# A change to a kernel

A Trainium2 kernel in raw Bass. Each change is traced through the code before it is run; then its result is given, and at the end why.

## The inputs

From the reference program:

~~~python
D_MODEL = 2048
BATCH = 1
SEQ = 256
DEPTH = 1
HEAD_DIM = 128
N_MIX_HEADS = D_MODEL // HEAD_DIM
NSA_HEADS = N_MIX_HEADS // 2
NSA_KV_GROUPS = 2
NSA_HPG = NSA_HEADS // NSA_KV_GROUPS
NSA_CMP_STRIDE = 16
NSA_CMP_LEN = 2 * NSA_CMP_STRIDE
NSA_SEL_BLOCK = 64
NSA_TOPN = 16
NSA_WINDOW = 512
NSA_FORCE_BONUS = 1.0e4
MOBA_HEADS = N_MIX_HEADS - NSA_HEADS
MOBA_BLOCK = 256
MOBA_TOPK = 3
Q_BLK = 64
MEM_LEN = 256
XA_HEADS = 4
XA_DIM = 128
PEER_HEADS = 8
PEER_NKEYS = 128
PEER_NEXPERTS = PEER_NKEYS * PEER_NKEYS
PEER_QDIM = 256
PEER_TOPK = 16
PEER_TOK_BLK = 128
DN_ALPHA = (2 * DEPTH) ** 0.25
DN_BETA = (8 * DEPTH) ** -0.25
LN_EPS = 1e-5
NSA_Q_COLS = NSA_HEADS * HEAD_DIM
NSA_KV_COLS = NSA_KV_GROUPS * HEAD_DIM
NSA_GATE_COLS = NSA_HEADS * 3
MOBA_COLS = MOBA_HEADS * HEAD_DIM
IN_SPLITS = [NSA_Q_COLS] + [NSA_KV_COLS] * 6 + [NSA_GATE_COLS] + [MOBA_COLS] * 3
IN_COLS = sum(IN_SPLITS)
kernel_name = 'nsa_moba_peer_deepnorm_hybrid'
def setup_inputs(seed: int = 0) -> dict:
    key = jax.random.key(seed)
    ks = jax.random.split(key, 24)
    nrm = lambda k, shape, s: jax.random.normal(k, shape, jnp.float32) * s
    L = DEPTH
    return {
        'x': nrm(ks[0], (BATCH, SEQ, D_MODEL), 1.0),
        'mem': nrm(ks[1], (BATCH, MEM_LEN, D_MODEL), 1.0),
        'w_in': nrm(ks[2], (L, D_MODEL, IN_COLS), D_MODEL ** -0.5),
        'cmp_pe_k': nrm(ks[3], (L, NSA_CMP_LEN, HEAD_DIM), 0.1),
        'cmp_w1_k': nrm(ks[4], (L, NSA_CMP_LEN, HEAD_DIM, HEAD_DIM), (NSA_CMP_LEN * HEAD_DIM) ** -0.5),
        'cmp_w2_k': nrm(ks[5], (L, HEAD_DIM, HEAD_DIM), HEAD_DIM ** -0.5),
        'cmp_pe_v': nrm(ks[6], (L, NSA_CMP_LEN, HEAD_DIM), 0.1),
        'cmp_w1_v': nrm(ks[7], (L, NSA_CMP_LEN, HEAD_DIM, HEAD_DIM), (NSA_CMP_LEN * HEAD_DIM) ** -0.5),
        'cmp_w2_v': nrm(ks[8], (L, HEAD_DIM, HEAD_DIM), HEAD_DIM ** -0.5),
        'w_out': nrm(ks[9], (L, NSA_Q_COLS + MOBA_COLS, D_MODEL), DN_BETA * (NSA_Q_COLS + MOBA_COLS) ** -0.5),
        'ln1_g': 1.0 + nrm(ks[10], (L, D_MODEL), 0.01),
        'ln1_b': nrm(ks[11], (L, D_MODEL), 0.01),
        'xa_wq': nrm(ks[12], (L, D_MODEL, XA_HEADS * XA_DIM), D_MODEL ** -0.5),
        'xa_wkv': nrm(ks[13], (L, D_MODEL, 2 * XA_HEADS * XA_DIM), D_MODEL ** -0.5),
        'xa_wo': nrm(ks[14], (L, XA_HEADS * XA_DIM, D_MODEL), DN_BETA * (XA_HEADS * XA_DIM) ** -0.5),
        'ln2_g': 1.0 + nrm(ks[15], (L, D_MODEL), 0.01),
        'ln2_b': nrm(ks[16], (L, D_MODEL), 0.01),
        'peer_wq': nrm(ks[17], (L, D_MODEL, PEER_HEADS * PEER_QDIM), D_MODEL ** -0.5),
        'peer_subkeys': nrm(ks[18], (L, PEER_HEADS, 2, PEER_NKEYS, PEER_QDIM // 2), (PEER_QDIM // 2) ** -0.5),
        'peer_u': nrm(ks[19], (L, PEER_NEXPERTS, D_MODEL), D_MODEL ** -0.5),
        'peer_v': nrm(ks[20], (L, PEER_NEXPERTS, D_MODEL), DN_BETA),
        'ln3_g': 1.0 + nrm(ks[21], (L, D_MODEL), 0.01),
        'ln3_b': nrm(ks[22], (L, D_MODEL), 0.01),
    }
def setup_inputs(seed=0):
    import zlib
    import numpy as np
    out = dict(_drawn_inputs(seed))
    spreads = {}
    factors = {'cmp_pe_k': 7.832, 'ln3_g': 5.529, 'ln3_b': 5.651}
    for name, (base, spread) in spreads.items():
        noise = np.random.default_rng([zlib.crc32(name.encode()), seed]).standard_normal(out[name].shape)
        drawn = base * np.exp(spread * noise) if base else spread * noise
        out[name] = __import__('jax').numpy.asarray(drawn.astype(out[name].dtype))
    for name, factor in factors.items():
        out[name] = (out[name] * factor).astype(out[name].dtype)
    return out
~~~

## The kernel

This version passes the check below. Parts that the changes do not touch are left out, as marked.

~~~python
from contextlib import ExitStack
import concourse.bass as bass
from concourse import mybir
F32 = mybir.dt.float32
F32R = mybir.dt.float32r
U32 = mybir.dt.uint32
ALU = mybir.AluOpType
ACT = mybir.ActivationFunctionType
AX_X = mybir.AxisListType.X
P = 128
T = 256
TT = T // P
D = 2048
KO = D // P
NQ = D // 512
HD = 128
NSA_H, MOBA_H, GROUPS = 8, 8, 2
CMP_STRIDE, CMP_LEN = 16, 32
N_CMP = T // CMP_STRIDE - 1
XA_H = 4
PEER_H, NKEYS, TOPK = 8, 128, 16
SCALE = float(HD) ** -0.5
ALPHA = 2.0 ** 0.25
EPS = 1e-5
MASKED = -1.0e30
TAKEN = -3.0e38
SLOPES = [2.0 ** (-(i + 1) / 2.0) for i in range(16)]
S_KC = 0
S_W1K = 8
S_NQ = 10
S_W1V = 18
S_GATE = 20
S_V = 21
S_MQK = 33
S_WOUT = 49
S_XK = 65
S_XV = 69
S_XQ = 73
S_XO = 77
S_PQ = 81
EARLY_G = 5
S_U0 = 97
S_V0 = S_U0 + 8 * EARLY_G
S_PEER = S_V0 + 8 * EARLY_G
GROUPS_P = 16
LATE_G = GROUPS_P - EARLY_G
PER_G = 16
N_SLOTS = S_PEER + LATE_G * PER_G
N_EARLY = 8 * EARLY_G
R = 4
AHEAD = R - 1
RP = 8
RV = 4
RH = 3
ND = 192
NS = T - ND
PAIRS = PEER_H * TOPK
GATHERS = PAIRS * NS // P
BUFS = 3
N_NQ, N_GATE, N_MQK, N_XK, N_XQ, N_PQ, N_U = 8, 16, 17, 33, 37, 41, 57
B_KS, B_KW, B_NQ, B_MQ = 0, 2, 4, 12
A_X = 4
A_MIX = A_X + 4
A_MEM = A_MIX + 4
A_H1 = A_MEM + 8
A_XO = A_H1 + XA_H
A_H2 = A_XO + 8
UNITS = 24
DEEP = 3
QUAD = 4
STAGE_T = 16
SQ = STAGE_T // QUAD
N_STAGE = ND // STAGE_T
QUADS = ND // QUAD
WHILE_LOADING = 4
CHOICE_S = 8 * EARLY_G - QUADS // 4 - WHILE_LOADING
GELU_G = 8
IN_G, IN_LOADING, IN_V0, IN_LATE = 6, 2, 16, 10
IN_LATE_U = 7
class Steps:
    def __init__(self, eng, sem):
        self.eng, self.sem, self.n = eng, sem, 0
    def done(self, ins):
        ins.then_inc(self.sem, 1)
        self.n += 1
    def settle(self):
        self.eng.wait_ge(self.sem, self.n)
def build(nc, a):
    with ExitStack() as ctx:
        def sb(name, shape, dt=F32, c=ctx):
            return c.enter_context(nc.sbuf_tensor(name, shape, dt))
        def sem(name):
            return ctx.enter_context(nc.semaphore(name))
        bank = [ctx.enter_context(nc.psum_tensor(f"bank{i}", [P, 512], F32)) for i in range(8)]
        with ExitStack() as c0:
            ring_raw = sb("ring_raw", [P, R, 2048], c=c0)
            ring_hi = sb("ring_hi", [P, R, 2048], F32R, c0)
            ring_lo = sb("ring_lo", [P, R, 2048], F32R, c0)
            actT_hi = sb("actT_hi", [P, KO, T], F32R, c0)
            actT_lo = sb("actT_lo", [P, KO, T], F32R, c0)
        with ExitStack() as c0:
            sb("below_split", [P, RV, 2048], c=c0)
            split_a = sb("split_a", [P, RH - 1, 2, 2048], F32R, c0)
            late_raw = sb("late_raw", [P, RP - RV, 2048], c=c0)
            gb3 = sb("gb3", [P, 2, D], c=c0)
        experts = sb("experts", [P, RP, 2048])
        early = sb("early", [P, 32, T])
        rows = sb("rows", [P, BUFS, D])
        hrow = sb("hrow", [P, D])
        ident = sb("ident", [P, P])
        stats = sb("stats", [P, TT, NQ, 6])
        mv2 = sb("mv2", [P, TT, 2])
        rstd = sb("rstd", [P, TT])
        with ExitStack() as c0:
            act_raw = sb("act_raw", [P, KO, T], c=c0)
        with ExitStack() as c0:
            CW = T + 16
            cmpT = sb("cmpT", [P, 4, CW], F32, c0)
            blocks_hl = sb("blocks_hl", [P, CMP_LEN, 2, 32], F32R, c0)
            hidT = sb("hidT", [P, 2, 32], F32, c0)
            hpart = sb("hpart", [P, 2, 32], F32, c0)
            pe_raw = sb("pe_raw", [P, 2, CMP_LEN], F32, c0)
            w2 = sb("w2", [P, 2, P], F32, c0)
        with ExitStack() as c0:
            heads = sb("heads", [P, KO, T], c=c0)
        hres = sb("hres", [P, TT, D])
        with ExitStack() as c1:
            qkT = sb("qkT", [P, 28, T], c=c1)
            vN = sb("vN", [P, TT, 1536], c=c1)
            dist = sb("dist", [P, 384], c=c1)
            distc = sb("distc", [P, TT, NSA_H, 16], c=c1)
            maskc = sb("maskc", [P, TT, NSA_H, 16], c=c1)
            pT = sb("pT", [P, 2, 384], c=c1)
            zc = sb("zc", [P, TT, NSA_H, 16], c=c1)
            pc = sb("pc", [P, TT, NSA_H, 16], c=c1)
            pcT = sb("pcT", [P, T], c=c1)
# ... lines 137 to 143 left out
            rr = sb("rr", [P, DEEP, 2], c=c1)
            with ExitStack() as c2:
                blocks = sb("blocks", [P, CMP_LEN, 32], c=c2)
            with ExitStack() as c2:
                hid_m = sb("hid_m", [P, NSA_H, P], F32, c2)
            with ExitStack() as c2:
                z = sb("z", [P, DEEP, 384], c=c2)
            gateT = pcT
        with ExitStack() as c1:
            gb = sb("gb", [P, 2, D], c=c1)
            mem_raw = sb("mem_raw", [P, KO, T], c=c1)
# ... lines 155 to 197 left out
        SQUARES = [P, PEER_H, TOPK, TOPK]
        def early_chunk(k):
            flat = early[:].rearrange("p c t -> p (c t)")
            return flat[:, k * ND:(k + 1) * ND]
        def raw_slot(n):
            if n < N_EARLY:
                return experts[:, n % RP, :], x_part[n % RP], n // RP + 1
            if n < 2 * N_EARLY:
                m = n - N_EARLY
                return experts[:, m % RV, :], x_part[m % RV], N_EARLY // RP + m // RV + 1
            k = n - 2 * N_EARLY
            if k % RP < RV:
                return experts[:, k % RP, :], x_part[k % RP], N_EARLY // RP + N_EARLY // RV + k // RP + 1
            return late_raw[:, k % RP - RV, :], late_part[k % RP - RV], k // RP + 1
        def v_slot(m):
            return N_EARLY + m if m < N_EARLY else 2 * N_EARLY + PER_G * ((m - N_EARLY) // 8) + 8 + (m - N_EARLY) % 8
        def v_split(m):
            slot = split_b[:] if m % RH == 0 else split_a[:, m % RH - 1]
            return slot[:, 0, :], slot[:, 1, :]
        cand = pq[:, 0:8, :].rearrange("p h (i j) -> p h i j", i=TOPK)
        hot = pq[:, 8:16, :].rearrange("p h (i j) -> p h i j", i=TOPK)
        landed = [sem(f"landed{r}") for r in range(R)]
        hi_ready = sem("hi_ready")
        lo_ready = sem("lo_ready")
        slots_done = sem("slots_done")
        tb_out = sem("tb_out")
        blocks_ready = sem("blocks_ready")
        blocks_hi = sem("blocks_hi")
        blocks_lo = sem("blocks_lo")
        hid_part = sem("hid_part")
        hid_sum = sem("hid_sum")
        gate_psum = sem("gate_psum")
        act_nb = sem("act_nb")
        dve_nb = sem("dve_nb")
        x_landed = [sem(f"x_landed{i}") for i in range(4)]
        const_landed = sem("const_landed")
        mem_landed = sem("mem_landed")
        res_landed = sem("res_landed")
        gb_landed = sem("gb_landed")
        subk_landed = sem("subk_landed")
        act_hi = sem("act_hi")
        act_lo = sem("act_lo")
        pool_step = sem("pool_step")
        consts = sem("consts")
        dve_step = sem("dve_step")
        act_step = sem("act_step")
        gate_exp = sem("gate_exp")
        gate_ready = sem("gate_ready")
        head_out = sem("head_out")
        hid_ready = sem("hid_ready")
        hidm_ready = sem("hidm_ready")
        kc_psum = sem("kc_psum")
# ... lines 250 to 308 left out
        gpair_landed = sem("gpair_landed")
        row_landed = [sem(f"row_landed{i}") for i in range(BUFS)]
        row_used = sem("row_used")
        wpair_gelu = sem("wpair_gelu")
        wpair_ready = sem("wpair_ready")
        back_ready = sem("back_ready")
        stored = sem("stored")
        gdram = nc.dram_tensor("gate_matrix", (P, N_STAGE, P, STAGE_T), F32, kind="Internal").ap()
        block = ctx.enter_context(nc.Block())
        @block.sync
        def _(sp):
            for s in range(R):
                k = slice(4 * s, 4 * s + 4)
                sp.dma_start(act_raw[:, k, :], a["xT"][:, k, :]).then_inc(x_landed[s], 16)
                sp.dma_start(ring_raw[:, s, :], a["stream"][s]).then_inc(landed[s], 16)
            rounds = (S_U0 - R) // R
            with sp.Fori(0, rounds) as i:
                for r in range(R):
                    sp.wait_ge(lo_ready, i * R + (r + 1))
                    sp.dma_start(ring_raw[:, r, :], a["stream"][i * R + (R + r)]).then_inc(landed[r], 16)
            for s in range(R + rounds * R, S_U0):
                sp.wait_ge(lo_ready, s - R + 1)
                sp.dma_start(ring_raw[:, s % R, :], a["stream"][s]).then_inc(landed[s % R], 16)
            sp.wait_ge(lo_ready, S_U0)
            for x in range(RP):
                if x == R:
                    sp.wait_ge(slots_done, S_U0)
                sp.dma_start(experts[:, x, :], a["stream"][S_U0 + x]).then_inc(x_part[x], 16)
            for n in range(RP, N_SLOTS - S_U0):
                m, k = n - N_EARLY, n - 2 * N_EARLY
                if m < RV:
                    sp.wait_ge(u_done, n - RP + 1 if m < 0 else N_EARLY - RP + RV * (RP // RV - 2) + m + 1)
                elif k < RV:
                    sp.wait_ge(v_lo, m - RV + 1)
                elif k < RP:
                    sp.wait_ge(wt_ready, N_EARLY)
                else:
                    g, i = (k - RP) // PER_G, (k - RP) % PER_G
                    if i < 8:
                        sp.wait_ge(u_done, N_EARLY + 8 * g + i + 1)
                    else:
                        sp.wait_ge(v_lo, N_EARLY + 8 * g + i - 8 + 1)
                tile, landing, _ = raw_slot(n)
                sp.dma_start(tile, a["stream"][S_U0 + n]).then_inc(landing, 16)
            for j in range(NQ):
                sp.wait_ge(ln_ready, 16 + 2 * (j + 1))
                cols = slice(j * 512, (j + 1) * 512)
                sp.dma_start(a["out"].rearrange("(t p) d -> p t d", p=P)[:, :, cols], hres[:, :, cols]).then_inc(stored, 16)
            sp.wait_ge(stored, 16 * NQ)
        @block.gpsimd
        def _(pool):
            st = Steps(pool, pool_step)
            st.done(pool.memset(ident[:], 0.0))
            st.done(pool.iota(dist[:, 0:P], [[1, P]], base=0, channel_multiplier=-1, allow_small_or_imprecise_dtypes=True))
            st.done(pool.iota(dist[:, P:384], [[1, T]], base=-P, channel_multiplier=-1, allow_small_or_imprecise_dtypes=True))
            st.done(pool.iota(distc[:], [[-P, TT], [0, NSA_H], [CMP_STRIDE, 16]], base=CMP_LEN - 1, channel_multiplier=-1,
# ... lines 365 to 396 left out
            pool.dma_start(subk[:], a["subkT"]).then_inc(subk_landed, 16)
            pool.iota(iota_row[:], [[1, P]], base=0, channel_multiplier=0, allow_small_or_imprecise_dtypes=True).then_inc(consts, 1)
            pool.wait_ge(slots_done, S_U0)
            for half in range(2):
                pool.dma_start(hrow[half * NS:(half + 1) * NS, :], hres[NS:P, 1, :]).then_inc(hrow_landed, 16)
# ... lines 402 to 422 left out
        def _(pe):
            PASSES = ((0, 0), (0, 1), (1, 0))
            ring = (ring_hi, ring_lo)
            act = (actT_hi, actT_lo)
            def block_slot(s, n, lap=None, fresh=None, tiles=(0, KO)):
                if tiles[0] == 0:
                    pe.wait_ge(lo_ready, s + 1 if lap is None else lap + (s + 1))
                for k in range(*tiles):
                    if fresh and k % 4 == 0:
                        pe.wait_ge(act_lo, fresh[k // 4])
                    for i, (w, x) in enumerate(PASSES):
                        last = pe.matmul(bank[n % 2][:, 0:T], ring[w][:, s % R, k * P:(k + 1) * P], act[x][:, k, :],
                                         start=(k == 0 and i == 0), stop=(k == KO - 1 and i == 2))
                if tiles[1] == KO:
                    last.then_inc(slots_done, 1)
            def row_slot(s, q, nq, outs, fresh=None):
                r = s % R
                pe.wait_ge(lo_ready, s + 1)
                if fresh:
                    pe.wait_ge(act_lo, fresh)
                for t in range(TT):
                    for j in range(4):
                        k = 4 * q + j
                        for n, (x, w) in enumerate(PASSES):
                            last = pe.matmul(outs[t][:, :], act[x][:, k, t * P:(t + 1) * P],
                                             ring[w][:, r, j * 512:(j + 1) * 512],
                                             start=(q == 0 and j == 0 and n == 0),
                                             stop=(q == nq - 1 and j == 3 and n == 2))
                last.then_inc(slots_done, 1)
            def pair(m):
                return bank[2 + 2 * (m % 2)], bank[3 + 2 * (m % 2)]
            for n in range(8):
                if n >= 2:
                    pe.wait_ge(tb_out, n - 1)
                block_slot(S_KC + n, n, fresh=(1, 2, 3, 4) if n == 0 else None)
            def compress(kv):
                out = bank[6 + kv]
                pe.wait_ge(blocks_lo, kv + 1)
                for half in range(2):
                    s = (S_W1K, S_W1V)[kv] + half
                    pe.wait_ge(lo_ready, s + 1)
                    for j in range(16):
                        l = 16 * half + j
                        w = [ring[i][:, s % R, j * P:(j + 1) * P] for i in range(2)]
                        pe.matmul(out[:, 0:64], w[0], blocks_hl[:, l].rearrange("p c n -> p (c n)"), start=(l == 0),
                                  stop=(l == CMP_LEN - 1), skip_group_check=True)
                        last = pe.matmul(out[:, 0:32], w[1], blocks_hl[:, l, 0, :], start=False, stop=(l == CMP_LEN - 1),
                                         skip_group_check=True)
                    last.then_inc(slots_done, 1)
            compress(0)
            for b in range(NSA_H):
                pe.wait_ge(tb_out, N_NQ + b - 1)
                block_slot(S_NQ + b, N_NQ + b)
            pe.wait_ge(const_landed, 32)
            pe.wait_ge(hid_ready, 1)
            pe.matmul(bank[6][:, 128:160], w2[:, 0, :], hidT[:, 0, :], start=True, stop=True).then_inc(kc_psum, 1)
            compress(1)
            pe.wait_ge(tb_out, N_GATE - 1)
            block_slot(S_GATE, N_GATE)
            for q in range(4):
                row_slot(S_V + q, q, 4, pair(0))
            pe.wait_ge(tb_out, N_GATE + 1)
            pe.wait_ge(hid_ready, 2)
            for t in range(TT):
                last = pe.transpose(bank[7][:, t * P:(t + 1) * P], gateT[:, t * P:(t + 1) * P], ident[:])
            last.then_inc(gate_psum, 1)
            pe.wait_ge(kc_ready, 1)
            for t in range(TT):
                for h in range(NSA_H):
                    g = h // (NSA_H // GROUPS)
                    c = (t * NSA_H + h) * 16
                    last = pe.matmul(bank[6][:, c:c + 16], qkT[:, B_NQ + h, t * P:(t + 1) * P], kcT[:, 16 * g:16 * g + 16],
                                     start=True, stop=True)
            last.then_inc(sc_psum, 1)
            for q in range(4):
# ... lines 498 to 513 left out
            def scores(u):
                qb, kb, _, _ = units[u]
                out = bank[4 + u % 2]
                pe.matmul(out[:, 0:P], qkT[:, qb, 0:P], qkT[:, kb, 0:P], start=True, stop=True)
                pe.matmul(out[:, P:384], qkT[:, qb, P:T], qkT[:, kb, :], start=True, stop=True).then_inc(s_ready, 1)
            def turn(u):
                pe.wait_ge(p_ready, 2 * (u + 1))
                if u >= 2:
                    pe.wait_ge(pt_out, u - 1)
                for i in range(3):
                    last = pe.transpose(bank[6 + u % 2][:, i * P:(i + 1) * P], z[:, u % DEEP, i * P:(i + 1) * P], ident[:])
                last.then_inc(pt_done, 1)
            def weigh(u):
# ... lines 527 to 538 left out
                pe.matmul(out[:, P:T], vN[:, 1, vcol:vcol + P], pT[:, u % 2, T:384], start=False, stop=True,
                          skip_group_check=True).then_inc(pv_done, 1)
            done = 0
            def moba_blocks(upto):
                nonlocal done
                while done < min(upto, 2 * MOBA_H):
                    pe.wait_ge(tb_out, N_MQK + done - 1)
                    block_slot(S_MQK + done, N_MQK + done)
                    done += 1
# ... lines 548 to 576 left out
            def turn_residual(kq, banks, ready):
                pe.wait_ge(ln_ready, ready)
                for t in range(TT):
                    for i in range(4):
                        k = 4 * kq + i
                        last = pe.transpose(bank[banks[t]][:, i * P:(i + 1) * P], hres[:, t, k * P:(k + 1) * P], ident[:])
                    last.then_inc(ht_done, 1)
# ... lines 584 to 639 left out
            def early_slot(k, tiles=(0, KO)):
                if tiles[0] == 0:
                    pe.wait_ge(tb_out, N_U + k - 1)
                    pe.wait_ge(x_part[k % RP], 16 * (k // RP + 1))
                for ko in range(*tiles):
                    last = pe.matmul(bank[(N_U + k) % 2][:, 0:ND], experts[:, k % RP, ko * P:(ko + 1) * P], h2T[:, ko, :],
                                     start=(ko == 0), stop=(ko == KO - 1))
                if tiles[1] == KO:
                    last.then_inc(u_done, 1)
# ... lines 649 to 668 left out
            def split_products(c, hi, lo, banks, first, final):
                both, small = banks
                pe.matmul(both[:, :], w_split[:, c, 0:P], hi, start=first, stop=False, skip_group_check=True)
                pe.matmul(both[:, :], w_split[:, c, 2 * P:3 * P], hi, start=False, stop=False, skip_group_check=True)
                pe.matmul(small[:, :], w_split[:, c, P:2 * P], hi, start=first, stop=False, skip_group_check=True)
                pe.matmul(both[:, :], w_split[:, c, 0:P], lo, start=False, stop=final, skip_group_check=True)
                return pe.matmul(small[0:ND - P, :], w_split[:, c, P:ND], lo, start=False, stop=final, skip_group_check=True)
# ... lines 676 to 691 left out
            def folded(j):
                pe.wait_ge(v_out, 4 + 2 * (NQ * (LATE_G - 1) + j + 1))
                if j >= 2:
                    pe.wait_ge(dve_nb, 16 + j - 1)
                cols = slice(j * 512, (j + 1) * 512)
                pe.matmul(bank[6 + j % 2][:, :], fold[:, 0:P], accC[:, cols], start=True, stop=False)
                pe.matmul(bank[6 + j % 2][:, :], fold[:, NS:NS + P], hrow[:, cols], start=False, stop=True).then_inc(back_ready, 1)
            for g in range(LATE_G):
                for i in range(8):
# ... lines 701 to 721 left out
                            c = 4 * half + c4
                            if j == 0:
                                pe.wait_ge(w_ready, N_EARLY + 8 * g + c + 1)
                            cols = slice(c4 * 512, (c4 + 1) * 512)
                            last = split_products(c, hi[:, cols], lo[:, cols], pair(j), c == 0, c == 7)
                        last.then_inc(v_used, 1)
                    if g == LATE_G - 1 and j:
                        if j == 1:
                            pe.wait_ge(row_used, 2 * GATHERS)
                        folded(j - 1)
            folded(NQ - 1)
        @block.scalar
        def _(act):
            st = Steps(act, act_step)
            def high(s, lap=None):
                r, laps = s % R, 16 * (s // R + 1)
                act.wait_ge(landed[r], laps if lap is None else lap * (16 // R) + laps)
                if lap is not None:
                    act.wait_ge(slots_done, lap + (s - AHEAD))
                elif s >= R:
                    act.wait_ge(slots_done, s - AHEAD)
                act.copy(ring_hi[:, r, :], ring_raw[:, r, :]).then_inc(hi_ready, 1)
            def deviation(n):
                act.wait_ge(var_ready, n)
                act.activation(rstd[:], rstd[:], ACT.Sqrt).then_inc(rstd_ready, 1)
            def rows_out(s, m, dst):
                act.wait_ge(slots_done, s + 1)
                for t in range(TT):
                    act.copy(dst(t), bank[2 + 2 * (m % 2) + t][:, :]).then_inc(act_nb, 1)
            def block_out(s, n, dst, scale=None, lap=None):
                act.wait_ge(slots_done, s + 1 if lap is None else lap + (s + 1))
                if scale is None:
                    ins = act.copy(dst, bank[n % 2][:, 0:T])
                else:
                    ins = act.mul(dst, bank[n % 2][:, 0:T], scale)
                ins.then_inc(tb_out, 1)
            for k in range(4):
                q = slice(4 * k, 4 * k + 4)
                act.wait_ge(x_landed[k], 16)
                act.copy(actT_hi[:, q, :], act_raw[:, q, :]).then_inc(act_hi, 1)
                if k < AHEAD:
                    high(k)
            for n in range(8):
                high(n + AHEAD)
                if n == 0:
                    act.wait_ge(act_lo, A_X)
                block_out(n, n, cmpT[:, n, 0:T] if n < 4 else qkT[:, n - 4, :])
            def blocks_high(kv):
                act.wait_ge(blocks_ready, kv + 1)
                act.copy(blocks_hl[:, :, 0, :], blocks[:]).then_inc(blocks_hi, 1)
            def hidden(kv):
                act.wait_ge(slots_done, (S_W1K, S_W1V)[kv] + 2)
                act.copy(hpart[:, kv, :], bank[6 + kv][:, 32:64]).then_inc(hid_part, 1)
                act.wait_ge(hid_sum, kv + 1)
                act.activation(hidT[:, kv, :], hpart[:, kv, :], ACT.Gelu_apprx_tanh).then_inc(hid_ready, 1)
            blocks_high(0)
            for s in range(S_W1K, S_NQ):
                high(s + AHEAD)
            hidden(0)
            blocks_high(1)
            for b in range(NSA_H):
                high(S_NQ + b + AHEAD)
                block_out(S_NQ + b, N_NQ + b, qkT[:, B_NQ + b, :], SCALE)
            act.wait_ge(kc_psum, 1)
            act.copy(kcT[:], bank[6][:, 128:160]).then_inc(kc_ready, 1)
            for s in range(S_W1V, S_GATE):
                high(s + AHEAD)
            hidden(1)
            high(S_GATE + AHEAD)
            block_out(S_GATE, N_GATE, gateT[:])
            for s in range(S_V, S_MQK):
                high(s + AHEAD)
                if s == S_V + 4:
                    act.wait_ge(gate_psum, 1)
                    act.activation(gates[:].rearrange("p t h b -> p t (h b)"),
# ... lines 797 to 804 left out
            for b in range(2):
                act.wait_ge(vc_psum, b + 1)
                act.copy(vcm[:, 4 * b:4 * b + 4, :].rearrange("p h d -> p (h d)"), bank[4 + b][:, :]).then_inc(vc_ready, 1)
            act.wait_ge(pct_psum, 1)
            act.copy(pcT[:], bank[7][:, 0:T]).then_inc(pct_ready, 1)
            units = causal_units()
            def exponentials(u):
                act.wait_ge(nm_ready, u + 1)
                for t, (c0, c1) in enumerate(((0, P), (P, 384))):
                    act.activation(z[:, u % DEEP, c0:c1], z[:, u % DEEP, c0:c1], ACT.Exp, bias=nm[:, u % DEEP, t:t + 1],
                                   accum_out=rs[:, u % DEEP, t:t + 1]).then_inc(e_done, 1)
            def turned_out(u):
                act.wait_ge(pt_done, u + 1)
                if u >= 2:
                    act.wait_ge(pv_done, u - 1)
                act.copy(pT[:, u % 2, :], bank[6 + u % 2][:, 0:384]).then_inc(pt_out, 1)
            def out_of_bank(u):
                h, i, kind = units[u][2], u // 3, u % 3
                if kind:
                    act.wait_ge(pv_done, u + 1)
                    act.copy(heads[:, h, :], bank[3 if kind == 2 else 2][:, 0:T]).then_inc(head_out, 1)
            done = 0
            def moba_blocks(upto):
                nonlocal done
                while done < min(upto, 2 * MOBA_H):
                    high(S_MQK + done + AHEAD)
                    block_out(S_MQK + done, N_MQK + done, qkT[:, B_MQ + done, :], SCALE if done % 2 == 0 else None)
                    done += 1
            moba_blocks(2)
            exponentials(0)
            for u in range(UNITS + 2):
# ... lines 836 to 841 left out
                if u < UNITS:
                    moba_blocks(3 + (2 * u + 2) // 3)
            act.wait_ge(slots_done, S_WOUT)
            for k in range(4):
                q = slice(4 * k, 4 * k + 4)
                act.wait_ge(head_out, 16)
                act.copy(actT_hi[:, q, :], heads[:, q, :]).then_inc(act_hi, 1)
            for s in range(S_WOUT, S_XK):
                high(s + AHEAD)
                if s >= S_XK - 4:
                    k = s - (S_XK - 4)
                    q = slice(4 * k, 4 * k + 4)
                    act.wait_ge(mem_landed, 16)
                    act.wait_ge(slots_done, s + 1)
                    act.copy(actT_hi[:, q, :], mem_raw[:, q, :]).then_inc(act_hi, 1)
            high(S_XK + AHEAD)
            deviation(1)
# ... lines 859 to 862 left out
            def residual_high(kq, first):
                for t in range(TT):
                    act.wait_ge(ht_done, first + 2 * kq + t + 1)
                    act.copy(actT_hi[:, 4 * kq:4 * kq + 4, t * P:(t + 1) * P],
                             bank[HT_BANKS[kq % 2][t]][:].rearrange("p (k t) -> p k t", k=4)).then_inc(act_hi, 1)
            for q in range(4):
                high(S_XV + q + AHEAD)
                act.wait_ge(slots_done, S_XV + q + 1)
                residual_high(q, 0)
            rows_out(S_XV + 3, 7, lambda t: xv[:, t, :])
# ... lines 873 to 880 left out
            for h in range(XA_H):
                act.wait_ge(xt_done, h + 1)
                if h >= 2:
                    act.wait_ge(xo_done, h - 1)
                act.copy(xpT[:, h % 2, :], bank[6 + h % 2][:, :]).then_inc(xt_out, 1)
                act.wait_ge(xo_done, h + 1)
                act.copy(actT_hi[:, h, :], bank[h % 2][:, 0:T]).then_inc(act_hi, 1)
            for j in range(NQ):
                high(S_XO + j + AHEAD)
            deviation(2)
            act.wait_ge(slots_done, S_PQ)
            for q in range(4):
                for t, n in ((0, P), (1, ND - P)):
                    act.wait_ge(ht_done, 8 + 2 * q + t + 1)
                    turned = bank[HT_BANKS[q % 2][t]][:].rearrange("p (k t) -> p k t", k=4)
                    act.copy(actT_hi[:, 4 * q:4 * q + 4, t * P:(t + 1) * P], turned).then_inc(act_hi, 1)
                    act.copy(h2T[:, 4 * q:4 * q + 4, t * P:t * P + n], turned[:, :, 0:n]).then_inc(h2_ready, 1)
            for b in range(16):
                if b + AHEAD < 16:
# ... lines 900 to 902 left out
            for i in range(4):
                act.copy(sc[:, 4 * i:4 * i + 4, :].rearrange("p b k -> p (b k)"), bank[i][:, :]).then_inc(key_out, 1)
            def early_activation(k):
                act.wait_ge(u_done, k + 1)
                act.activation(early_chunk(k), bank[(N_U + k) % 2][:, 0:ND], ACT.Gelu_apprx_tanh).then_inc(tb_out, 1)
            for k in range(CHOICE_S):
                early_activation(k)
# ... lines 910 to 931 left out
            def load_gates(q):
                if q >= 2:
                    act.wait_ge(wt_ready, 4 * (q - 1))
                act.dma_start(gbuf[:, q % 2], gdram[:, :, 4 * q:4 * q + 4, :]).then_inc(g_landed[q % 2], 16)
            def v_high(m):
                tile, landing, count = raw_slot(v_slot(m))
                act.wait_ge(landing, 16 * count)
                if m >= RH:
                    act.wait_ge(v_used, m - RH + 1)
                elif m:
                    act.wait_ge(u_done, N_EARLY - 4 + 2 * m)
                act.copy(v_split(m)[0], tile).then_inc(v_hi, 1)
            def w_high(c):
                act.wait_ge(wt_ready, c + 1)
                if c >= 8:
                    act.wait_ge(v_used, c - 7 if c < N_EARLY else c - c % 8)
                act.copy(w_split[:, c % 8, 0:ND], wt[:, c % 2, :]).then_inc(w_hi, 1)
                if c % 4 == 3 and c // 4 + 2 < 4 * 8:
                    load_gates(c // 4 + 2)
# ... lines 951 to 967 left out
            for n, j in enumerate(V0_LAST):
                if n < NQ - 1:
                    act.wait_ge(v_bank, n + 1)
                else:
                    act.wait_ge(v_used, N_EARLY)
                act.copy(accC[:, j * 512:(j + 1) * 512], bank[V0_BANKS[j][1]][:, :]).then_inc(c_out, 1)
            for g in range(EARLY_G, GROUPS_P):
                for i in range(8):
                    c = 8 * g + i
                    act.wait_ge(u_done, c + 1)
                    act.wait_ge(wt_ready, c - 1)
                    act.activation(ga[:, i % 2, :], bank[(N_U + i) % 2][:, 0:ND], ACT.Gelu_apprx_tanh).then_inc(tb_out, 1)
                    if i:
                        w_high(c - 1)
                    if 3 <= i < 3 + RH:
                        v_high(8 * g + i - 3)
                w_high(8 * g + 7)
                for i in range(8):
                    if i + RH < 8:
                        v_high(8 * g + i + RH)
                if g == GELU_G:
                    act.wait_ge(row_used, GATHERS)
                    act.activation(wpair[:], apair[:], ACT.Gelu_apprx_tanh).then_inc(wpair_gelu, 1)
            deviation(3)
        @block.vector
        def _(dve):
            st = Steps(dve, dve_step)
            def low(s, lap=None):
                r = s % R
                dve.wait_ge(hi_ready, s + 1 if lap is None else lap + (s + 1))
                dve.tensor_tensor(ring_lo[:, r, :], ring_raw[:, r, :], ring_hi[:, r, :].bitcast(F32),
                                  ALU.subtract).then_inc(lo_ready, 1)
            def part(ap, src):
                return dve.tensor_tensor(ap[1], src, ap[0].bitcast(F32), ALU.subtract)
            for k in range(4):
                q = slice(4 * k, 4 * k + 4)
                dve.wait_ge(act_hi, k + 1)
                part((actT_hi[:, q, :], actT_lo[:, q, :]), act_raw[:, q, :]).then_inc(act_lo, 1)
                if k < AHEAD:
                    low(k)
            dve.wait_ge(act_lo, A_X)
            st.done(dve.memset(cmpT[:, :, T:], 0.0))
            for s in range(4):
                low(s + AHEAD)
            def blocks_sum(kv):
                dve.wait_ge(const_landed, 32)
                for g in range(GROUPS):
                    src = cmpT[:, 2 * kv + g, 0:CW]
                    windows = bass.AP(src.tensor, src.offset, [src.ap[0], [1, CMP_LEN], [CMP_STRIDE, 16]])
                    ins = dve.tensor_tensor(blocks[:, :, 16 * g:16 * g + 16], windows,
                                            pe_raw[:, kv, :].unsqueeze(2).broadcast_to([P, CMP_LEN, 16]), ALU.add)
                    st.done(ins)
                st.settle()
                dve.sem_inc(blocks_ready, 1)
            def blocks_low(kv):
                dve.wait_ge(blocks_hi, kv + 1)
                part((blocks_hl[:, :, 0, :], blocks_hl[:, :, 1, :]), blocks[:]).then_inc(blocks_lo, 1)
            def hidden_sum(kv):
                dve.wait_ge(hid_part, kv + 1)
                dve.tensor_tensor(hpart[:, kv, :], hpart[:, kv, :], bank[6 + kv][:, 0:32], ALU.add).then_inc(hid_sum, 1)
            dve.wait_ge(tb_out, 4)
            st.settle()
            blocks_sum(0)
            for s in range(4, S_W1K):
                low(s + AHEAD)
            blocks_low(0)
            for s in range(S_W1K, S_NQ):
                low(s + AHEAD)
            hidden_sum(0)
            blocks_sum(1)
            blocks_low(1)
            for s in range(S_NQ, S_GATE):
                low(s + AHEAD)
                if s == S_NQ:
                    dve.wait_ge(blocks_lo, 2)
                    st.done(dve.memset(hid_m[:], 0.0))
            hidden_sum(1)
            dve.wait_ge(hid_ready, 2)
            st.settle()
            for h in range(NSA_H):
                g = h // (NSA_H // GROUPS)
                ins = dve.tensor_copy(hid_m[:, h, 16 * h:16 * h + N_CMP], hidT[:, 1, 16 * g:16 * g + N_CMP])
            ins.then_inc(hidm_ready, 1)
            for s in range(S_GATE, S_V + 5):
                low(s + AHEAD)
            dve.wait_ge(gate_exp, 1)
            gflat = gates[:].rearrange("p t h b -> p (t h b)")
            st.done(dve.tensor_scalar(gflat, gflat, 1.0, None, ALU.add))
            st.settle()
            st.done(dve.reciprocal(gflat, gflat))
            dve.wait_ge(sc_psum, 1)
            dve.wait_ge(consts, NSA_H)
            st.done(dve.tensor_tensor(zc[:].rearrange("p t h n -> p (t h n)"), bank[6][:, 0:256],
                                      distc[:].rearrange("p t h n -> p (t h n)"), ALU.add))
            st.settle()
            th = lambda ap: ap[:].rearrange("p t h -> p (t h)")
# ... lines 1064 to 1071 left out
            st.settle()
            st.done(dve.tensor_reduce(th(dc), thn(pc), AX_X, ALU.add))
            st.settle()
            st.done(dve.tensor_scalar(th(dc), th(dc), 0.5, None, ALU.max))
# ... lines 1076 to 1086 left out
            def biased(u):
                h = units[u][2]
                slope = SLOPES[2 * h] if h < NSA_H else SLOPES[2 * (h - NSA_H) + 1]
                dve.wait_ge(s_ready, u + 1)
                if u >= DEEP:
                    dve.wait_ge(pt_done, u - DEEP + 1)
                dve.scalar_tensor_tensor(out=z[:, u % DEEP, :], in0=dist[:], scalar=slope, in1=bank[4 + u % 2][:, 0:384],
                                         op0=ALU.mult, op1=ALU.add).then_inc(z_done, 1)
                dve.wait_ge(z_done, u + 1)
                for t, (c0, c1) in enumerate(((0, P), (P, 384))):
                    ins = dve.tensor_reduce(nm[:, u % DEEP, t:t + 1], z[:, u % DEEP, c0:c1], AX_X, ALU.max, negate=True)
                ins.then_inc(nm_ready, 1)
            def normed(u):
                h = units[u][2]
                dve.wait_ge(e_done, 2 * (u + 1))
                if u >= DEEP:
                    dve.wait_ge(p_ready, 2 * (u - DEEP + 1))
                ins = dve.reciprocal(rr[:, u % DEEP, :], rs[:, u % DEEP, :])
                if h < NSA_H:
                    st.done(ins)
                    st.settle()
                    ins = dve.tensor_tensor(rr[:, u % DEEP, :], rr[:, u % DEEP, :], gates[:, :, h, 1 + u % 3], ALU.mult)
                ins.then_inc(r_ready, 1)
            done = 0
            def moba_blocks(upto):
                nonlocal done
                while done < min(upto, 2 * MOBA_H):
                    low(S_MQK + done + AHEAD)
                    done += 1
# ... lines 1116 to 1125 left out
            def add_rows(s, bank0, j, scale, nb, stat):
                for t in range(TT):
                    h = hres[:, t, j * 512:(j + 1) * 512]
                    dve.scalar_tensor_tensor(out=h, in0=h, scalar=scale, in1=bank[bank0 + t][:, :], op0=ALU.mult,
                                             op1=ALU.add).then_inc(dve_nb, 1)
                if stat:
                    dve.wait_ge(dve_nb, nb)
                    for t in range(TT):
                        st.done(dve.bn_stats(stats[:, t, j, :], hres[:, t, j * 512:(j + 1) * 512]))
            def norm(gains, n, meanwhile=()):
# ... lines 1136 to 1146 left out
                for j in range(NQ + 1):
# ... lines 1148 to 1155 left out
                    if j:
                        c = slice((j - 1) * 512, j * 512)
                        dve.wait_ge(dve_step, marked)
                        for t in range(TT):
                            dve.scalar_tensor_tensor(out=hres[:, t, c], in0=hres[:, t, c], scalar=rstd[:, t:t + 1],
                                                     in1=gains[:, 1, c], op0=ALU.mult, op1=ALU.add).then_inc(ln_ready, 1)
                    if spare and j == 2:
                        spare.pop(0)()
            def add_folded(j):
                h = hres[:, 1, j * 512:(j + 1) * 512]
                dve.wait_ge(back_ready, j + 1)
                dve.scalar_tensor_tensor(out=h, in0=h, scalar=ALPHA, in1=bank[6 + j % 2][:, :], op0=ALU.mult,
                                         op1=ALU.add).then_inc(dve_nb, 1)
                dve.wait_ge(dve_nb, 16 + j + 1)
                st.done(dve.bn_stats(stats[:, 1, j, :], h))
            def residual_low(kq, hi_first):
                for t in range(TT):
                    dve.wait_ge(act_hi, hi_first + 2 * kq + t + 1)
                    if hi_first == A_XO:
                        dve.wait_ge(h2_ready, 2 * kq + t + 1)
                    sl = (slice(None), slice(4 * kq, 4 * kq + 4), slice(t * P, (t + 1) * P))
                    part((actT_hi[sl], actT_lo[sl]),
                         bank[HT_BANKS[kq % 2][t]][:].rearrange("p (k t) -> p k t", k=4)).then_inc(act_lo, 1)
            for k in range(4):
                q = slice(4 * k, 4 * k + 4)
                dve.wait_ge(act_hi, A_X + k + 1)
                part((actT_hi[:, q, :], actT_lo[:, q, :]), heads[:, q, :]).then_inc(act_lo, 1)
            for j in range(NQ):
                for q in range(4):
                    s = S_WOUT + 4 * j + q
                    low(s + AHEAD)
                    if j == NQ - 1:
                        k = slice(4 * q, 4 * q + 4)
                        dve.wait_ge(act_hi, A_MIX + q + 1)
                        part((actT_hi[:, k, :], actT_lo[:, k, :]), mem_raw[:, k, :]).then_inc(act_lo, 1)
                dve.wait_ge(slots_done, s + 1)
                dve.wait_ge(res_landed, 16)
                add_rows(s, 2 + 2 * ((3 + j) % 2), j, ALPHA, 2 * (j + 1), True)
# ... lines 1194 to 1213 left out
            for h in range(XA_H):
                dve.wait_ge(act_hi, A_H1 + h + 1)
                part((actT_hi[:, h, :], actT_lo[:, h, :]), bank[h % 2][:, 0:T]).then_inc(act_lo, 1)
            for j in range(NQ):
                s = S_XO + j
                low(s + AHEAD)
                dve.wait_ge(slots_done, s + 1)
                add_rows(s, 2 + 2 * (j % 2), j, ALPHA, 8 + 2 * (j + 1), True)
            norm(gb, 2)
# ... lines 1223 to 1312 left out
            def gathers(upto):
                nonlocal seen
                while seen < min(upto, 2 * GATHERS):
                    gathered(seen)
                    seen += 1
# ... lines 1318 to 1330 left out
            def v_low(m):
                hi, lo = v_split(m)
                dve.wait_ge(v_hi, m + 1)
                dve.tensor_tensor(lo, raw_slot(v_slot(m))[0], hi.bitcast(F32), ALU.subtract).then_inc(v_lo, 1)
            def gated(src, c):
                if c % 4 == 0:
                    dve.wait_ge(g_landed[c // 4 % 2], 16 * (c // 8 + 1))
                if c >= 2:
                    dve.wait_ge(w_ready, c - 1)
                staged = lambda ap: ap.rearrange("p (s t) -> p s t", s=N_STAGE)
                dve.tensor_tensor(staged(wt[:, c % 2, :]), staged(src), gbuf[:, c // 4 % 2, :, c % 4, :],
                                  ALU.mult).then_inc(wt_ready, 1)
            def w_low(c):
                dve.wait_ge(w_hi, c + 1)
                w, whole = w_split[:, c % 8, :], wt[:, c % 2, :]
                dve.tensor_tensor(w[:, ND:2 * P], whole[:, P:ND], w[:, P:ND].bitcast(F32), ALU.subtract)
                dve.tensor_tensor(w[:, 2 * P:3 * P], whole[:, 0:P], w[:, 0:P].bitcast(F32), ALU.subtract).then_inc(w_ready, 1)
            def gather_experts(g, j):
                cols = slice(j * 512, (j + 1) * 512)
                outs = (2 + 2 * (j % 2), 3 + 2 * (j % 2))
                dve.wait_ge(v_used, 8 * g + 2 * j + 2)
                dve.wait_ge(v_out, 4 + max(0, 2 * (NQ * (g - EARLY_G - 1) + j + 1)))
                dve.tensor_tensor(hres[:, 0, cols], hres[:, 0, cols], bank[outs[0]][:, :], ALU.add).then_inc(v_out, 1)
                dve.tensor_tensor(accC[:, cols], accC[:, cols], bank[outs[1]][:, :], ALU.add).then_inc(v_out, 1)
            gathers(IN_G + IN_LOADING // 2)
            v_low(0)
# ... lines 1357 to 1373 left out
            for n, j in enumerate(V0_LAST):
# ... lines 1375 to 1379 left out
                dve.scalar_tensor_tensor(out=h, in0=h, scalar=ALPHA, in1=bank[V0_BANKS[j][0]][:, :], op0=ALU.mult,
                                         op1=ALU.add).then_inc(v_out, 1)
            dve.wait_ge(c_out, NQ)
            for g in range(EARLY_G, GROUPS_P):
# ... lines 1384 to 1409 left out
HT_BANKS = ((6, 7), (2, 3))
# ... lines 1411 to 1413 left out
def causal_units():
    units = []
    for h in range(NSA_H):
        g = h // (NSA_H // GROUPS)
        units.append((B_NQ + h, B_KS + g, h, g * HD))
        units.append((B_NQ + h, B_KW + g, h, 256 + g * HD))
        units.append((B_MQ + 2 * h, B_MQ + 2 * h + 1, NSA_H + h, 512 + h * HD))
    return units
# ... lines 1422 to 1424 left out
    def columns(w):
        n = w.shape[1] // P
        return w.reshape(KO, P, n, P).transpose(2, 1, 0, 3).reshape(n, P, KO * P)
    def rows(w):
        q, n = w.shape[0] // 512, w.shape[1] // 512
        return w.reshape(q, 4, P, n, 512).transpose(3, 0, 2, 1, 4).reshape(n * q, P, 2048)
# ... lines 1431 to 1433 left out
    stream = np.zeros((N_SLOTS, P, 2048), np.float32)
# ... lines 1435 to 1469 left out
def kernel(**inputs):
    import concourse.bacc as bacc
    from concourse.bass_utils import run_bass_kernel_spmd
    nc = bacc.Bacc("TRN2", target_bir_lowering=False, num_devices=1)
    arrays = lay_out(inputs)
    aps = {n: nc.dram_tensor(f"in_{n}", v.shape, F32, kind="ExternalInput").ap() for n, v in arrays.items()}
    aps["out"] = nc.dram_tensor("out", (T, D), F32, kind="ExternalOutput").ap()
    build(nc, aps)
    r = run_bass_kernel_spmd(nc, [{f"in_{n}": v for n, v in arrays.items()}], core_ids=[0])
    return r.results[0]["out"].reshape(1, T, D)
~~~

## The check

Each version is built for the chip and then run in the instruction-level simulator with its race detector on. The run must end, and the outputs must be finite and agree with the reference within bounds. A version can fail by a data race, a semaphore race, a deadlock, NaN or inf, wrong values, a read of memory that it has not written, or a refusal by the build. The simulator fills memory that was never written with NaN and refuses most reads of bytes that still belong to an earlier tile.

## Change 1, to the kernel above

~~~diff
--- before.py
+++ after.py
@@ -65,6 +65,7 @@
 A_H1 = A_MEM + 8
 A_XO = A_H1 + XA_H
 A_H2 = A_XO + 8
+PLAIN = (S_W1K, S_W1K + 1, S_W1V, S_W1V + 1)
 UNITS = 24
 DEEP = 3
 QUAD = 4
@@ -116,9 +117,7 @@
         with ExitStack() as c0:
             CW = T + 16
             cmpT = sb("cmpT", [P, 4, CW], F32, c0)
-            blocks_hl = sb("blocks_hl", [P, CMP_LEN, 2, 32], F32R, c0)
             hidT = sb("hidT", [P, 2, 32], F32, c0)
-            hpart = sb("hpart", [P, 2, 32], F32, c0)
             pe_raw = sb("pe_raw", [P, 2, CMP_LEN], F32, c0)
             w2 = sb("w2", [P, 2, P], F32, c0)
         with ExitStack() as c0:
@@ -222,10 +221,6 @@
         slots_done = sem("slots_done")
         tb_out = sem("tb_out")
         blocks_ready = sem("blocks_ready")
-        blocks_hi = sem("blocks_hi")
-        blocks_lo = sem("blocks_lo")
-        hid_part = sem("hid_part")
-        hid_sum = sem("hid_sum")
         gate_psum = sem("gate_psum")
         act_nb = sem("act_nb")
         dve_nb = sem("dve_nb")
@@ -321,13 +316,11 @@
                 k = slice(4 * s, 4 * s + 4)
                 sp.dma_start(act_raw[:, k, :], a["xT"][:, k, :]).then_inc(x_landed[s], 16)
                 sp.dma_start(ring_raw[:, s, :], a["stream"][s]).then_inc(landed[s], 16)
-            rounds = (S_U0 - R) // R
-            with sp.Fori(0, rounds) as i:
-                for r in range(R):
-                    sp.wait_ge(lo_ready, i * R + (r + 1))
-                    sp.dma_start(ring_raw[:, r, :], a["stream"][i * R + (R + r)]).then_inc(landed[r], 16)
-            for s in range(R + rounds * R, S_U0):
-                sp.wait_ge(lo_ready, s - R + 1)
+            for s in range(R, S_U0):
+                if s - R in PLAIN:
+                    sp.wait_ge(slots_done, s - R + 1)
+                else:
+                    sp.wait_ge(lo_ready, s - R + 1)
                 sp.dma_start(ring_raw[:, s % R, :], a["stream"][s]).then_inc(landed[s % R], 16)
             sp.wait_ge(lo_ready, S_U0)
             for x in range(RP):
@@ -456,18 +449,14 @@
                     pe.wait_ge(tb_out, n - 1)
                 block_slot(S_KC + n, n, fresh=(1, 2, 3, 4) if n == 0 else None)
             def compress(kv):
-                out = bank[6 + kv]
-                pe.wait_ge(blocks_lo, kv + 1)
+                pe.wait_ge(blocks_ready, kv + 1)
                 for half in range(2):
                     s = (S_W1K, S_W1V)[kv] + half
-                    pe.wait_ge(lo_ready, s + 1)
+                    pe.wait_ge(landed[s % R], 16 * (s // R + 1))
                     for j in range(16):
                         l = 16 * half + j
-                        w = [ring[i][:, s % R, j * P:(j + 1) * P] for i in range(2)]
-                        pe.matmul(out[:, 0:64], w[0], blocks_hl[:, l].rearrange("p c n -> p (c n)"), start=(l == 0),
-                                  stop=(l == CMP_LEN - 1), skip_group_check=True)
-                        last = pe.matmul(out[:, 0:32], w[1], blocks_hl[:, l, 0, :], start=False, stop=(l == CMP_LEN - 1),
-                                         skip_group_check=True)
+                        last = pe.matmul(bank[6 + kv][:, 0:32], ring_raw[:, s % R, j * P:(j + 1) * P], blocks[:, l, :],
+                                         start=(l == 0), stop=(l == CMP_LEN - 1))
                     last.then_inc(slots_done, 1)
             compress(0)
             for b in range(NSA_H):
@@ -734,6 +723,9 @@
         def _(act):
             st = Steps(act, act_step)
             def high(s, lap=None):
+                if s in PLAIN:
+                    act.sem_inc(hi_ready, 1)
+                    return
                 r, laps = s % R, 16 * (s // R + 1)
                 act.wait_ge(landed[r], laps if lap is None else lap * (16 // R) + laps)
                 if lap is not None:
@@ -766,19 +758,12 @@
                 if n == 0:
                     act.wait_ge(act_lo, A_X)
                 block_out(n, n, cmpT[:, n, 0:T] if n < 4 else qkT[:, n - 4, :])
-            def blocks_high(kv):
-                act.wait_ge(blocks_ready, kv + 1)
-                act.copy(blocks_hl[:, :, 0, :], blocks[:]).then_inc(blocks_hi, 1)
             def hidden(kv):
                 act.wait_ge(slots_done, (S_W1K, S_W1V)[kv] + 2)
-                act.copy(hpart[:, kv, :], bank[6 + kv][:, 32:64]).then_inc(hid_part, 1)
-                act.wait_ge(hid_sum, kv + 1)
-                act.activation(hidT[:, kv, :], hpart[:, kv, :], ACT.Gelu_apprx_tanh).then_inc(hid_ready, 1)
-            blocks_high(0)
+                act.activation(hidT[:, kv, :], bank[6 + kv][:, 0:32], ACT.Gelu_apprx_tanh).then_inc(hid_ready, 1)
             for s in range(S_W1K, S_NQ):
                 high(s + AHEAD)
             hidden(0)
-            blocks_high(1)
             for b in range(NSA_H):
                 high(S_NQ + b + AHEAD)
                 block_out(S_NQ + b, N_NQ + b, qkT[:, B_NQ + b, :], SCALE)
@@ -995,6 +980,9 @@
             def low(s, lap=None):
                 r = s % R
                 dve.wait_ge(hi_ready, s + 1 if lap is None else lap + (s + 1))
+                if s in PLAIN:
+                    dve.sem_inc(lo_ready, 1)
+                    return
                 dve.tensor_tensor(ring_lo[:, r, :], ring_raw[:, r, :], ring_hi[:, r, :].bitcast(F32),
                                   ALU.subtract).then_inc(lo_ready, 1)
             def part(ap, src):
@@ -1019,30 +1007,19 @@
                     st.done(ins)
                 st.settle()
                 dve.sem_inc(blocks_ready, 1)
-            def blocks_low(kv):
-                dve.wait_ge(blocks_hi, kv + 1)
-                part((blocks_hl[:, :, 0, :], blocks_hl[:, :, 1, :]), blocks[:]).then_inc(blocks_lo, 1)
-            def hidden_sum(kv):
-                dve.wait_ge(hid_part, kv + 1)
-                dve.tensor_tensor(hpart[:, kv, :], hpart[:, kv, :], bank[6 + kv][:, 0:32], ALU.add).then_inc(hid_sum, 1)
             dve.wait_ge(tb_out, 4)
             st.settle()
             blocks_sum(0)
             for s in range(4, S_W1K):
                 low(s + AHEAD)
-            blocks_low(0)
             for s in range(S_W1K, S_NQ):
                 low(s + AHEAD)
-            hidden_sum(0)
+            dve.wait_ge(slots_done, S_W1K + 2)
             blocks_sum(1)
-            blocks_low(1)
             for s in range(S_NQ, S_GATE):
                 low(s + AHEAD)
-                if s == S_NQ:
-                    dve.wait_ge(blocks_lo, 2)
-                    st.done(dve.memset(hid_m[:], 0.0))
-            hidden_sum(1)
             dve.wait_ge(hid_ready, 2)
+            st.done(dve.memset(hid_m[:], 0.0))
             st.settle()
             for h in range(NSA_H):
                 g = h // (NSA_H // GROUPS)
~~~

### Trace

**Step 1. The diff, in order.**
- Constants: `PLAIN = (8, 9, 18, 19)`.
- Allocation: `blocks_hl` and `hpart` go, so `hidT`, `pe_raw` and `w2` move down.
- Semaphores: `blocks_hi`, `blocks_lo`, `hid_part`, `hid_sum` go.
- SP: the `Fori` is unrolled. Reloads over a PLAIN slot wait on `slots_done`, the others on `lo_ready`.
- PE `compress`: waits on `blocks_ready` and `landed`, reads `ring_raw` and `blocks` in fp32, writes `bank[6 + kv][:, 0:32]`.
- ACT `high`: for PLAIN, only `act.sem_inc(hi_ready, 1)`.
- ACT `hidden`: Gelu straight from PSUM. `blocks_high` goes.
- DVE `low`: for PLAIN, waits on `hi_ready`, then `dve.sem_inc(lo_ready, 1)`.
- DVE: `blocks_low` and `hidden_sum` go, a `slots_done` wait comes before `blocks_sum(1)`, and the `hid_m` memset moves.

**Step 2. Moved bytes.** The region holds `cmpT` at 0 to 4351, `hidT` to 4607, `pe_raw` to 4863 and `w2` to 5887. Formerly `hidT` began at 12544. The region overlays `act_raw`, whose second quarter is bytes 4096 to 8191. Is `hidT` written too early? Its Gelu is behind `act.wait_ge(act_lo, A_X)`, which covers all four quarters. The DMA of `pe_raw` and `w2` is in left-out Pool lines; its wait is not visible. Later `heads` 4 and 5 cover these bytes. ACT writes them after `vc_psum`, which follows `w2`'s last use, and `hidT`'s readers finish before `hidm_ready` and `kc_psum`. No fault is visible.

**Step 3. The fp32 matmul.** Stationary is `ring_raw` [128,128], moving is `blocks[:, l, :]` [128,32], output 32 columns of one bank. All are F32, as are the operands of the existing `w2`/`hidT` matmul. `start` is true at l = 0 and `stop` at l = 31, through both halves. The old hi/lo sum is replaced by a full fp32 product, so values should hold.

**Step 4. Ring reload.** For s = 12, SP waits `slots_done` >= 9, given by compress half 0 (slot 8). For s = 13 it waits for 10, for s = 14 `lo_ready` >= 11. For s = 22 and 23 it waits `slots_done` >= 19 and 20. PE waits `landed[0]` >= 48 for slot 8, the third load there, and `landed[2]` >= 80 for slot 18, the fifth. The fourth load of slot 0 cannot be issued until PE has passed 48, so no partial DMA counts mix.

**Step 5. Can it deadlock?** DVE runs `blocks_sum(0)` before `low(7)`. PE does slots 0 to 7, then slot 8 with `blocks_ready` = 1. `high(12)` needs `slots_done` >= 9 and its load needs the same; both come from slot 8 itself. DVE then does `low(11)`, `low(12)` and waits `slots_done` >= 10, given by slot 9. Nothing in slot 9 needs DVE beyond `blocks_ready` 1. `low(13)` after `blocks_sum(1)` serves PE's slot 13. The chain moves.

**Step 6. `blocks` and `hid_m`.** `blocks_sum(1)` overwrites `blocks` after `slots_done` >= 10, when PE has read l = 31 of kv 0. `hid_m` shares the bytes of `blocks`. Its memset follows `hid_ready` >= 2, which follows `slots_done` >= 20, the last read for kv 1. `st.settle()` orders the memset before the copies. Both are closed.

**Step 7. Banks 6 and 7.** `hidden(0)` reads bank 6 after `slots_done` 10; PE returns to bank 6 after `hid_ready` 1. `hidden(1)` reads bank 7, and the gate transposes wait for `hid_ready` 2. No collision.

**Step 8. Order of the bare increments on `hi_ready`.** ACT for n = 4 issues `high(7)`: `act.copy(ring_hi[:, 3, :], ...)` with its increment on completion, the eighth. Then `block_out(4)` waits `slots_done` >= 5 and issues a copy. For n = 5, `high(8)` is only `act.sem_inc(hi_ready, 1)`. What holds it until copy 7 has completed? The waits between are for slot 4's matmuls, which do not depend on copy 7. The Trainium skill's page "PSUM — Partial Sum Buffer" states that semaphore operations run on the sequencer, which waits only for earlier instructions to be dispatched, so such an increment is no completion signal. Copies 0 to 6 give 7 and the bare increment can give 8. DVE's `low(7)` waits `hi_ready` >= 8, which either increment can meet. If the bare one does, `low(7)` reads `ring_hi` slot 3 before it is written.

**Step 9. The same on `lo_ready`.** After `blocks_sum(0)`, DVE issues `low(7)`, a 2048-element fp32 subtract, then `low(8)`: `wait_ge(hi_ready, 9)` and `dve.sem_inc(lo_ready, 1)`. Does the value 9 prove `low(7)` done? It comes from ACT, which depends on PE slot 4 and not on `low(7)`. No wait for the completion of `low(7)` stands between. `lo_ready` is 7 with `low(7)` in flight, and the bare increment can make it 8. Two waits look for that value: PE `block_slot(7)`, which reads `ring_lo` slot 3, and SP for s = 11, which overwrites `ring_raw` slot 3 while the subtract reads it. The VectorE page's DRAIN holds the next engine instruction, not a sequencer increment, and is stated to be no visibility fence.

**Step 10. Is it covered by timing?** Slot 4's 48 matmuls take several microseconds, so in a typical run copy 7 may finish first. That is duration, not an ordering edge. The older `dve.sem_inc(blocks_ready, 1)` stands behind `st.settle()`, a wait for the completion of the sums before it; the new ones lack such a wait for the copies and subtracts.

**Step 11. The second group.** At b = 5 ACT does the bare increment for 18 after `high(17)`; the wait between them is `slots_done` >= 15, from slot 14, again independent of copy 17. `low(18)` follows `low(17)` in the same way. Between 8 and 9 both increments are bare, and copy 10 increments later. The fault recurs at slots 7 and 17 only.

**Step 12. Weighing.** Allocation, matmul operands, reloads, banks and liveness hold on the printed lines. The bare increments on `hi_ready` and `lo_ready` are unordered with the completion increments just before them, and waits on the value 8 can be met by either. A detector that checks ordering should report a semaphore race first, at `hi_ready` or `lo_ready`. The data races on ring slot 3 follow from it. The remaining chance of a pass is that the simulator treats a bare increment as in order behind the engine's earlier instructions.

Verdict before the run: it fails with a semaphore race (chance of passing: 27 in 100).

### Result

The version failed with a semaphore race.

~~~text
SemaphoreRace: Activation (I-11303) increments semaphore 104:hi_ready from 8 to 9 and is not ordered after DVE (I-13315)'s wait for it >= 7, which can be met by Activation (I-11295) (incremented it to 7) and also by this update: on hardware the wait may pass after either.
~~~

## Trying a fix

Step 8 found it. `I-11303` is the bare increment of `high(8)`, 8 to 9; `I-11295` is copy 6, counted by `low(6)`'s wait for 7. The increment must follow earlier completions. Step 9's `lo_ready` slip, and slots 18 and 19, need the same.

~~~diff
--- before.py
+++ after.py
@@ -725,4 +725,5 @@
             def high(s, lap=None):
                 if s in PLAIN:
+                    act.wait_ge(hi_ready, s)
                     act.sem_inc(hi_ready, 1)
                     return
@@ -982,4 +983,5 @@
                 dve.wait_ge(hi_ready, s + 1 if lap is None else lap + (s + 1))
                 if s in PLAIN:
+                    dve.wait_ge(lo_ready, s)
                     dve.sem_inc(lo_ready, 1)
                     return
~~~

Before slot `s`, exactly `s` increments have been issued on each semaphore, so each new wait is met only when all earlier copies or subtracts have completed; the bare increment then follows everything a smaller wait counted. Each engine waits only for its own earlier work, so no cycle arises. The counts stay the same. What remains is a second fault behind this one, likely around the left-out Pool load of `pe_raw` and `w2` into moved bytes. Chance of passing: 86 in 100.

The patched version passed the check.

The pass bears out the missing order on `hi_ready`. No run tested the `lo_ready` hunk alone, and the patched version was not run on a chip. The patch cures the fault: each bare increment now follows the earlier completions on its semaphore. "`lo_ready` slip, and slots 18 and 19, need the same" goes too far: on each semaphore slot 19, like slot 9, comes next after a bare increment that already waits, so its own waits add nothing. The sentence "What remains is a second fault behind this one" is not borne out: the run showed no second fault, at the loads of `pe_raw` and `w2` or elsewhere. The printed lines show no other bare increment that lacks such a wait.

## Why change 1 failed

The deciding rule is in the Trainium skill's PSUM page: the sequencer waits only for dispatch, while an engine-attached update fires on completion. Before the change every increment of `hi_ready` was attached to an `act.copy`, and ScalarE is strict FIFO, so a count meant that all earlier copies were done. `lo_ready` rested in the same way on the `tensor_tensor` instructions. A chip can be harmed, since the subtract would use stale `ring_hi` (not run).

The trace in hindsight. The forecast was right. Step 8 decided it: a bare `sem_inc` on `hi_ready` behind a copy whose completion ScalarE does not await first.

One step is false. Step 11 says "The fault recurs at slots 7 and 17 only"; the message names the wait for >= 7, which is `low(6)`, so slot 6 is exposed too, and by the same count slot 16 in the second group. Step 8 named the wait for >= 8, one later than the one reported.

The result settles step 12's doubt: the checker does not treat a bare increment as in order behind earlier engine work. Step 9's `lo_ready` race was not reported; the patched version puts a wait before that increment as well. Step 2 leaned on left-out Pool lines for the `pe_raw` and `w2` loads.

To carry over. When a change puts a bare `sem_inc` on a counting semaphore, check for each wait at a lower threshold that the increment is ordered after that wait, or after the increments that the wait counted. If it is ordered after neither, the wait may be met too early, and this is to be checked for every such threshold, not only the last one.
